# A change to a kernel

A Trainium2 kernel in Tile. Each change is traced through the code before it is run; then its result is given, and at the end why.

## The inputs

From the reference program:

~~~python
D_MODEL = 1024
BATCH = 1
SEQ = 2048
DEPTH = 1
CHUNK = 64
N_BRANCH = 4
BRANCH = D_MODEL // N_BRANCH
D_MIX = N_BRANCH * BRANCH
EPS = 1e-6
CONV_A_WIDTH = 3
CONV_A_GROUPS = 4
GLA_HEADS = 4
GLA_DK = BRANCH // 2
GLA_DV = BRANCH
GLA_GATE_RANK = 16
GLA_TAU = 16.0
POOL_WINDOWS = (2, 4, 8, 16)
POOL_GROUP = BRANCH // len(POOL_WINDOWS)
SSD_HEAD_DIM = 64
SSD_HEADS = BRANCH // SSD_HEAD_DIM
SSD_GROUPS = 2
SSD_STATE = 128
SSD_CONV = 4
SSD_XBC = BRANCH + 2 * SSD_GROUPS * SSD_STATE
PROJ_SPLITS = (BRANCH, BRANCH, BRANCH, BRANCH,
               GLA_DK, GLA_DK, GLA_DV, GLA_GATE_RANK, GLA_DV,
               BRANCH, BRANCH,
               BRANCH, SSD_XBC, SSD_HEADS)
D_PROJ = sum(PROJ_SPLITS)
kernel_name = 'hybrid_parallel_conv_gla_pool_ssd'
_first_inputs = setup_inputs
_narrow_inputs = setup_inputs
~~~

The reference program's inputs, by name, type and shape:

~~~text
x: float32 [1, 2048, 1024]
norm_w: float32 [1, 1024]
w_in: float32 [1, 1024, 3348]
conv_a_w: float32 [1, 3, 256]
gla_gate_w: float32 [1, 16, 128]
gla_gate_b: float32 [1, 128]
gla_norm_w: float32 [1, 64]
pool_w: float32 [1, 4, 64, 64]
pool_scale: float32 [1, 256]
ssd_conv_w: float32 [1, 4, 768]
ssd_conv_b: float32 [1, 768]
ssd_dt_bias: float32 [1, 4]
ssd_a_log: float32 [1, 4]
ssd_d: float32 [1, 4]
ssd_norm_w: float32 [1, 256]
w_out: float32 [1, 1024, 1024]
final_norm_w: float32 [1024]
~~~

## The kernel

This version passes the check below. Parts that the changes do not touch are left out, as marked.

~~~python
from contextlib import ExitStack
import numpy as np
import concourse.bass as bass
import concourse.tile as tile
from concourse import mybir
from concourse._compat import with_exitstack
F32 = mybir.dt.float32
F32R = mybir.dt.float32r
I32 = mybir.dt.int32
AF = mybir.ActivationFunctionType
ALU = mybir.AluOpType
PSUM = bass.MemoryType.PSUM
DRAM = bass.MemoryType.DRAM
P = 128
D = 1024
SEQ = 2048
KD = D // P
KH = KD // 2
CH = 64
SEG = 1024
NSEG = SEQ // SEG
HALF = 512
TT = SEG // P
NCS = SEG // CH
EPS = 1e-6
RS = -8192.0
NWARM = 4
NW = 20
NG = 10
TPT = 3
WINS = (2, 4, 8, 16)
KVN = 276
OFF = dict(a_h=0, a_b=256, a_c=512, a_z=768, q=1024, k=1152, v=1280, lr=1536, g_z=1552,
           p_u=1808, p_z=2064, s_z=2320, xs=2576, B=2832, C=3088, dt=3344)
PAIRS = ('qk', 'B', 'xs', 'C', 'a_h', 'a_c', 'a_b', 'a_z', 'p_u', 'p_z')
BLOCKS = [b for n in PAIRS if n != 'p_u' for b in ((('q', 0), ('k', 0)) if n == 'qk' else ((n, 0), (n, 1)))]
NBLK = len(BLOCKS)
PC = {}
_n = 0
for _name, _w in (('caw', 6), ('psc', 2), ('scw', 24), ('scb', 6), ('gnw', 1), ('snw', 2), ('dtb', 4), ('alog', 4),
                  ('dsk', 4), ('iw', 2), ('icnt', 32), ('up', 1), ('hm', 4), ('ind', 2), ('id', P), ('msk', P)):
    PC[_name] = _n
    _n += _w
NPAR = _n
# ... lines 45 to 51 stand in the diff
    ps = ctx.enter_context(tc.tile_pool(name="ps", bufs=4))
    pkv = ctx.enter_context(tc.tile_pool(name="pkv", bufs=1))
    pg = ctx.enter_context(tc.tile_pool(name="pg", bufs=NG))
    psm = ctx.enter_context(tc.tile_pool(name="psm", bufs=2))
    dr = ctx.enter_context(tc.tile_pool(name="dr", bufs=1, space=DRAM))
    ps_acc = ctx.enter_context(tc.tile_pool(name="ps_acc", bufs=4, space=PSUM))
    ps_tr = ctx.enter_context(tc.tile_pool(name="ps_tr", bufs=2, space=PSUM))
    ps_up = ctx.enter_context(tc.tile_pool(name="ps_up", bufs=2, space=PSUM))
    uid = [0]
    def nm(s):
        uid[0] += 1
        return f"{s}_{uid[0]}"
    def acc():
        return ps_acc.tile([P, 512], F32, tag="acc", name=nm("acc"))
    def tr(n="tr"):
        return ps_tr.tile([P, 512], F32, tag="tr", name=nm(n))
    def gen(n="g"):
        return pg.tile([P, 528], F32, tag="g", name=nm(n))
    def wt(n, dtype=F32R):
        return pw.tile([P, 512], dtype, tag="w", name=nm(n))
    def ht(n):
        return ph.tile([P, KH, HALF], F32R, tag="h", name=nm(n))
    def s8(n, shape):
        return ps.tile(shape, F32, tag="s", name=nm(n))
# ... lines 76 to 78 left out
    for _ in range(NWARM):
        pe.matmul(wp_[:, 0:256], lhsT=wz_[:, 0:P], rhs=wz_[:, 0:256], start=True, stop=True)
    nwt = cp.tile([P, KD], F32, name="nwt")
# ... lines 82 to 87 left out
    def pcol(name, i=0, n=1):
        return prm[:, PC[name] + i:PC[name] + i + n]
# ... lines 90 to 100 left out
    szd = dr.tile([SEQ // P, P, 512], F32, name="szd")
    wd = dr.tile([2, P, D], F32, name="wd")
    def rsqrt(ssq, inv, n, v=None):
        y = psm.tile([P, 16], F32, tag="ny", name=nm("ny"))[:, :n]
        a = psm.tile([P, 16], F32, tag="na", name=nm("na"), bufs=1)[:, :n]
        if v is None:
            v = psm.tile([P, 16], F32, tag="nv", name=nm("nv"), bufs=1)[:, :n]
            vec.tensor_scalar(v, ssq, inv, EPS, ALU.mult, ALU.add)
        vec.tensor_single_scalar(a.bitcast(I32), v.bitcast(I32), 1, ALU.logical_shift_right)
        vec.tensor_scalar(y.bitcast(I32), a.bitcast(I32), -1, 0x5f3759df, ALU.mult, ALU.add)
        for c in (3.0, 12.0, 768.0):
            if n == 1:
                vec.scalar_tensor_tensor(a, y, v, y, ALU.mult, ALU.mult)
            else:
                vec.tensor_tensor(a, y, v, ALU.mult)
                vec.tensor_tensor(a, a, y, ALU.mult)
            vec.scalar_tensor_tensor(y, a, c, y, ALU.subtract, ALU.mult)
        return y
    def split(raw, hi, lo):
        act.copy(hi, raw)
        vec.tensor_sub(lo, raw, hi.bitcast(F32))
    def split_w(raw, n=512):
        hi, lo = wt("wh")[:, :n], wt("wl")[:, :n]
        split(raw, hi, lo)
        return hi, lo
    queue = []
    chunks = [None]
    prep_ = [None]
    side = [None]
# ... lines 130 to 136 stand in the diff
            e[0] -= 1
            if e[0] <= 0:
                queue.remove(e)
                e[1]()
    def drain(g):
        if isinstance(g, list):
            slot, g = g, g[0]
            slot[0] = None
        for _ in g or ():
            pass
    def prep7(load, w7):
# ... lines 148 to 173 stand in the diff
            ks = slice(k * P, (k + 1) * P)
            for i, (a, b) in enumerate(((wh, hl), (wh, hh), (wl, hh))):
                pe.matmul(o[:, cs], lhsT=a[:, ks], rhs=b[:, k, cs], start=start and k == 0 and i == 0,
                          stop=k == KH - 1 and i == 2, skip_group_check=True)
# ... lines 178 to 211 stand in the diff
    def copy_(dst, o):
        act.copy(dst, o)
    def ev_copy(dst):
        return lambda o: act.copy(dst, o)
    def split_h(raw, k0=0, k1=KH, pair_=None):
        hi, lo = pair_ or (ht("hh"), ht("hl"))
        split(raw[:, k0:k1, :], hi[:, k0:k1, :], lo[:, k0:k1, :])
        return hi, lo
    def split_quarter(raw):
# ... lines 221 to 241 left out
    def row_scale(hf, rt):
        ssq = psm.tile([P, 4, 2], F32, tag="ssq", name=nm("ssq"))
        for j in range(4):
            for h in range(2):
                xk = gen("xk")[:, :512]
                sp.dma_start(xk, xtok[hf * 4 + j][:, h * 512:(h + 1) * 512])
                act.activation(xk, xk, AF.Square, accum_out=ssq[:, j, h:h + 1])
        sm = psm.tile([P, 4], F32, tag="sm", name=nm("sm"))
        vec.tensor_tensor(sm, ssq[:, :, 0], ssq[:, :, 1], ALU.add)
        rstd = rsqrt(sm, 1.0 / D, 4)
        vec.tensor_single_scalar(rt, rstd, 1.0 / RS, ALU.mult)
    def along_rows(cols):
        tp = tr()
        for j in range(4):
            pe.matmul(tp[:, j * P:(j + 1) * P], lhsT=cols[:, j:j + 1].to_broadcast([P, P]), rhs=ident,
                      start=True, stop=True)
        rb = gen("rb")[:, :512]
        act.copy(rb, tp)
        return rb
    def fold_pu(j):
        wt_ = [wt("wr", F32) for _ in range(2)]
        for h in range(2):
            sp.dma_start(wt_[h], wpu[j][:, h * 512:(h + 1) * 512])
        mix = gen("mix")[:, :P]
        sp.dma_start(mix, pw_[j])
        def fold(h):
            tp = tr()
            for i in range(4):
                pe.matmul(tp[:, i * P:(i + 1) * P], lhsT=wt_[h][:, i * P:(i + 1) * P], rhs=mix, start=True, stop=True)
            raw = gen("fw")[:, :512]
            act.copy(raw, tp)
            sp.dma_start(wd[j][:, h * 512:(h + 1) * 512], raw)
        later(2, lambda: fold(0))
        later(4, lambda: fold(1))
    last_exp = [None]
    def gate(f, kv):
        lp = tr()
        for j in range(4):
            pe.transpose(lp[0:16, j * P:(j + 1) * P], kv[:, f * 4 + j, 256:272], ident)
        rst = pg.tile([P, 528], F32R, tag="g", name=nm("rst"))[0:96, :512]
        pool.memset(rst.bitcast(F32), 1.0)
        act.copy(rst[0:16, :], lp[0:16, :])
        vec.tensor_sub(rst[32:48, :], lp[0:16, :], rst[0:16, :].bitcast(F32))
        act.copy(rst[64:80, :], lp[0:16, :])
        return rst
    def gate_decay(rsts, aG, es):
        ts_ = []
        after = None
        for rst in rsts:
# ... lines 291 to 293 left out
            after = act.activation(t, gp, AF.Abs)
            ts_.append((t, gp))
        with tc.issue_after(after.ins):
            after = act.preload_act_table_set("natural_log_exp_and_others")
        with tc.issue_after(after.ins):
# ... lines 299 to 302 left out
            for f, (t, gp) in enumerate(ts_):
                t3 = t.rearrange("p (c t) -> p c t", c=8)
# ... lines 305 to 314 left out
    def dt_chain(kv, wt_, aD):
        def t32(n):
            return psm.tile([P, TT, 4], F32, tag=n, name=nm(n), bufs=1)
        x, e, r, m, s2 = t32("d0"), t32("d1"), t32("d2"), t32("d3"), t32("d4")
# ... lines 319 to 331 left out
        vec.scalar_tensor_tensor(x, m, -1.0, ea.unsqueeze(1).to_broadcast([P, TT, 4]), ALU.mult, ALU.mult)
        later(2, lambda: dt_decay(x, m, wt_, aD))
    def dt_decay(x, m, wt_, aD):
        xf = x.rearrange("p a b -> p (a b)")
        sx = tr()
        pe.matmul(sx[:, 0:32], lhsT=msk, rhs=xf, start=True, stop=True)
        act.activation(wt_.rearrange("p a b -> p (a b)"), sx[:, 0:32], AF.Exp)
        vec.tensor_tensor(wt_, wt_, m, ALU.mult)
        tp = tr()
        for par_ in range(2):
# ... lines 342 to 348 stand in the diff
                pe.transpose(tp[:, j * P:(j + 1) * P], t[:, j * P:(j + 1) * P], ident)
            fn(tp)
# ... lines 351 to 362 stand in the diff
                    pe.matmul(o[h * 32:(h + 1) * 32, 0:CH], lhsT=kt[r, tt, h * 32:(h + 1) * 32],
                              rhs=kv[r, tt, h * CH:(h + 1) * CH], start=True, stop=True)
            for r, o in zip(rows, up):
                for g in range(2):
                    pe.matmul(o[:, CH + g * P:CH + (g + 1) * P], lhsT=bt[r, tt, g, :],
                              rhs=wx[r, g * P:(g + 1) * P], start=True, stop=True)
            return up
        def outputs(tt, st):
            oy = tr("oy")
            tok = [slice((2 * tt + i) * CH, (2 * tt + i + 1) * CH) for i in range(2)]
# ... lines 373 to 382 left out
        def advance(tt, i, up):
            c = 2 * tt + i
            vec.scalar_tensor_tensor(sg, sg, aG[:, c:c + 1], up[:, 0:CH], ALU.mult, ALU.add)
            sb = psm.tile([P, 4, CH], F32, tag="sb", name=nm("sb"))
            pool.tensor_tensor(sb, sg.unsqueeze(1).to_broadcast([P, 4, CH]),
                               pcol('hm', 0, 4).unsqueeze(2).to_broadcast([P, 4, CH]), ALU.mult)
            so = state['sd']
            sn = psm.tile([P, 256], F32, tag="sd", name=nm("sd"), bufs=2)
            vec.tensor_tensor(sn.rearrange("p (h c) -> p h c", h=4), so.rearrange("p (h c) -> p h c", h=4),
                              aD[:, i, tt, :].unsqueeze(2).to_broadcast([P, 4, CH]), ALU.mult)
            vec.tensor_tensor(sn, sn, up[:, CH:CH + 256], ALU.add)
# ... lines 394 to 433 stand in the diff
                pe.transpose(tp[:, b * P:(b + 1) * P], kv[:, tt, b * P:(b + 1) * P], ident)
            for b in range(2):
                pe.transpose(tp[:, (2 + b) * P:(3 + b) * P], xs[:, tt, b * P:(b + 1) * P], ident)
            y = gen("y")[:, :512]
            act.activation(y[:, 0:256], tp[:, 0:256], AF.Copy, scale=pcol('gnw'))
            for b in range(2):
                act.activation(y[:, (2 + b) * P:(3 + b) * P], tp[:, (2 + b) * P:(3 + b) * P], AF.Copy,
                               scale=pcol('snw', b))
# ... lines 442 to 450 stand in the diff
    QS = ((0, 0), (0, 1), (1, 0), (1, 1))
    def ssd_conv(s, name, i0, fin):
        xin = {q: gen("xin") for q in QS}
        body = {q: xin[q][:, 3:515] for q in QS}
        def conv(j, f):
            i = i0 + j
            x = xin[j, f]
            vec.tensor_copy(x[:, 0:3], xin[j, 0][:, 512:515] if f else halo_x[:, i, :])
            if f and s + 1 < NSEG:
                vec.tensor_copy(halo_x[:, i, :], x[:, 512:515])
            t = gen("t")[:, :512]
# ... lines 462 to 468 stand in the diff
        def ev21(o):
            act.copy(body[1, 0], o)
# ... lines 471 to 485 stand in the diff
        return ev_copy(q[:, 0:HALF]), lambda o: key(0, o), q[:, HALF:SEG], kd[1], copy_, copy_, done
    hs = {}
    def a_pair(s, name):
        if name == 'a_h':
            hs.update({q: gen("ah")[:, :512] for q in QS})
            return ev_copy(hs[0, 0]), ev_copy(hs[1, 0]), hs[0, 1], hs[1, 1], copy_, copy_, lambda j: None
        if name == 'a_c':
            us = {q: gen("u") for q in QS}
            body = {q: us[q][:, 2:514] for q in QS}
            def conv(j, f, o=None):
                u, t = us[j, f], hs[j, f]
                vec.tensor_copy(u[:, 0:2], us[j, 0][:, 512:514] if f else halo_u[:, j, :])
                vec.tensor_tensor(body[j, f], body[j, f] if o is None else o, t, ALU.mult)
# ... lines 499 to 511 stand in the diff
            if name == 'a_z':
                act.activation(b[q], b[q] if o is None else o, AF.Silu)
                o = None
            vec.tensor_tensor(hs[q], b[q] if o is None else o, hs[q], ALU.mult)
            if name == 'a_z':
                spill(s, q[1], q[0], hs[q])
        def done(j):
            if j != 1:
                mul((1, 1) if j == 0 else (0, 1))
        return lambda o: mul((0, 0), o), lambda o: mul((1, 0), o), b[0, 1], b[1, 1], copy_, copy_, done
    means = {}
    def pu_pair(s):
        xs_ = {q: gen("X") for q in QS}
        body = {q: xs_[q][:, 16:528] for q in QS}
        def win(j, f):
# ... lines 527 to 531 left out
            B = gen("B")
# ... lines 533 to 540 left out
            if s == 0 and f == 0:
                vec.tensor_tensor(A[:, 0:16], B[:, 16:32], pcol('icnt', 16 * j, 16), ALU.mult)
            vec.scalar_tensor_tensor(A[:, 16:528], B[:, 16:528], pcol('iw', j), X[:, 16:528], ALU.mult, ALU.subtract)
            if s == 0 and f == 0:
                vec.tensor_sub(A[:, 16:32], A[:, 0:16], X[:, 16:32])
        def ev11(o):
            act.copy(body[0, 0], o)
            win(0, 0)
        def ev21(o):
            act.copy(body[1, 0], o)
# ... lines 551 to 559 stand in the diff
        def mul(q, o=None):
            j, f = q
            act.activation(b[q], b[q] if o is None else o, AF.Silu)
            vec.scalar_tensor_tensor(b[q], means[q][:, 16:528], pcol('psc', j), b[q], ALU.mult, ALU.mult)
            spill(s, f, 4 + j, b[q])
        def done(j):
            if j != 1:
                mul((1, 1) if j == 0 else (0, 1))
        return lambda o: mul((0, 0), o), lambda o: mul((1, 0), o), b[0, 1], b[1, 1], copy_, copy_, done
# ... lines 569 to 583 left out
    def quarter(f, h):
        return raws.setdefault((f, h), s8("xq", [P, KH, HALF]))
    std = {}
    def prep_first(f, k0, k1, n):
        h = k0 // KH
        raw = quarter(f, h)
        if (f, h) not in std:
            std[f, h] = (ht("hh"), ht("hl"))
        for k in range(k0, k1, n):
            ks = slice(k % KH, k % KH + n)
            sp.dma_start(raw[:, ks, :], xT[f, :, k:k + n, :])
            for c in range(k, k + n):
                if c % 2 and f == 0 and c > 1:
                    act.activation(raw[:, c % KH, :], raw[:, c % KH, :], AF.Copy, scale=nwt[:, c:c + 1])
# ... lines 598 to 607 stand in the diff
        return split_w(raw)
    wk = []
    for k0, k1, n in ((0, 1, 1), (1, 2, 1), (2, 3, 1), (3, 4, 1), (4, 6, 2), (6, 8, 2)):
        prep_first(0, k0, k1, n)
        wk += [load_kv(k) for k in range(k0, k1)]
    sp.dma_start(prm, par)
    act.activation(ea, pcol('alog', 0, 4), AF.Exp)
    gst = cp.tile([96, P], F32R, name="gst")
    gw3 = gen()[0:96, 0:P]
    sp.dma_start(gw3, gw)
# ... lines 618 to 634 stand in the diff
            yield 1
    def split_gen(dst, i, raw):
        dst[i] = (ht("hh"), ht("hl"))
        for k in range(0, KH, 2):
            split_h(raw, k, k + 2, dst[i])
            yield 1
    def diff(eng, o, x, y, op=ALU.subtract):
        for k in range(0, KH, 2):
            eng.tensor_tensor(o[:, k:k + 2, :], x[:, k:k + 2, :], y[:, k:k + 2, :], op)
            yield 1
    def chain(*gs):
        for g in gs:
            yield from g
# ... lines 648 to 656 stand in the diff
            for f in range(2):
                rb = along_rows(rt[:, f, :])
                for h in range(2):
                    for k in range(0, KH, 2):
                        r = quarter(f, h)[:, k:k + 2, :]
                        vec.tensor_tensor(r, r, rb.unsqueeze(1).to_broadcast([P, 2, HALF]), ALU.mult)
                        yield 1
            for n, r in (('b11', b11), ('b21', b21), ('b22', b22)):
                yield from split_gen(H, n, r)
        else:
            H.update(b11=std[0, 0], b21=std[0, 1], b22=std[1, 1])
        yield from diff(vec, b11, b11, b12)
        yield from diff(pool, b12, b12, b22)
        yield from diff(vec, b22, b22, b11, ALU.add)
        yield from split_gen(H, 't2', b22)
        yield from diff(pool, b21, b21, b22)
        for n, r in (('t1', b11), ('t3', b12), ('t4', b21)):
            yield from split_gen(H, n, r)
    def wout_gen(H):
        b11, b12, b21, b22 = [quarter(c, h) for h in range(2) for c in range(2)]
        yield from split_gen(H, 'b11', b11)
        yield from diff(vec, b11, b11, b12)
        t2 = pkv.tile([P, KH, HALF], F32, tag="kv", name=nm("t2"))
        yield from diff(vec, t2, b22, b11, ALU.add)
        yield from diff(pool, b12, b12, b22)
        yield from split_gen(H, 't2', t2)
        yield from split_gen(H, 'b21', b21)
        yield from diff(pool, b21, b21, t2)
# ... lines 685 to 691 stand in the diff
        aD = psm.tile([P, 2, TT, 4], F32, tag="aD", name=nm("aD"), bufs=1)
        wt_ = psm.tile([P, TT, 4], F32, tag="wt", name=nm("wt"), bufs=1)
        es, rsts = [], []
        H = {}
        for f in range(2):
            if f and s == 0:
                for k in range(0, KD, 2):
                    prep_first(1, k, k + 2, 2)
            if f == 0:
                o = [acc() for _ in range(4)]
# ... lines 702 to 710 left out
            if f == 0:
                if s:
                    drain(half_gen(1))
            later(3, lambda f=f: rsts.append(gate(f, kv)))
        later(6, lambda: gate_decay(rsts, aG, es))
        later(7, lambda: dt_chain(kv, wt_, aD))
        wzt = [load_z(k) for k in range(KD)]
        side[0] = rows_gen(s, H)
        def spill_z(i, o):
            z = gen("z")[:, :512]
            act.copy(z, o)
            sp.dma_start(szd[s * TT + i], z)
        for tt in range(4):
# ... lines 724 to 730 stand in the diff
        for i in range(4):
            spill_z(4 + i, o[i])
        drain(side)
# ... lines 734 to 747 stand in the diff
            transposed(t, lambda tp: act.copy(xs[:, f * 4:f * 4 + 4, j * P:(j + 1) * P],
                                              tp.rearrange("p (a b) -> p a b", a=4)))
        def fin_C(j, f, t):
            act.activation(cc[:, j, f * HALF:(f + 1) * HALF], t, AF.Silu)
        def after_chunks(tt):
            if tt % 4 == 3:
                later(1, lambda: gate_outputs(s, tt // 4, kv, xs, rt))
        def consumers(name):
            if name == 'qk':
                return qk_pair(q, kt, es)
            if name in ('B', 'xs', 'C'):
                i0, fin = dict(B=(2, fin_B), xs=(0, fin_xs), C=(4, fin_C))[name]
                return ssd_conv(s, name, i0, fin)
            if name == 'p_u':
                return pu_pair(s)
            if name == 'p_z':
                return pz_pair(s)
# ... lines 765 to 777 stand in the diff
                    later(1, lambda: fold_pu(0))
                    later(6, lambda: fold_pu(1))
            if name == 'a_c' and s + 1 < NSEG:
                for f in range(2):
# ... lines 782 to 798 stand in the diff
        sp.dma_start(fw[c], fnw[:, c * 512:(c + 1) * 512].to_broadcast([P, 512]))
        vec.tensor_single_scalar(fw[c], fw[c], 1.0 / RS, ALU.mult)
    def square(r, x, sq, i, cs=slice(0, 512)):
        act.activation(x[:, cs], r, AF.Square, accum_out=sq[:, i:i + 1])
        if i == 0:
            vec.tensor_scalar(sq[:, 3:4], sq[:, 0:1], 1.0 / D, EPS, ALU.mult, ALU.add)
        else:
            vec.scalar_tensor_tensor(sq[:, 3:4], sq[:, i:i + 1], 1.0 / D, sq[:, 3:4], ALU.mult, ALU.add)
    def emit(tt, r, sq):
        rs = rsqrt(None, None, 1, v=sq[:, 3:4])
        for c in range(2):
            cs = slice(c * 512, (c + 1) * 512)
            vec.scalar_tensor_tensor(r[:, cs], r[:, cs], rs, fw[c], ALU.mult, ALU.mult)
            sp.dma_start(out[tt, :, cs], r[:, cs])
    def load_x(tt):
        xk = []
        for c in range(2):
            x = gen("xk")[:, :512]
            sp.dma_start(x, xtok[tt][:, c * 512:(c + 1) * 512])
            xk.append(x)
        return xk
# ... lines 820 to 856 stand in the diff
    c = np.ascontiguousarray
    x0 = np.asarray(x)[0]
    a = {}
    a['xtok'] = c(x0.reshape(SEQ // P, P, D))
    a['xT'] = c(x0.reshape(SEQ // HALF, HALF, KD, P).transpose(0, 3, 2, 1))
    w = np.asarray(w_in)[0]
    wk = np.concatenate([w[:, OFF['v']:OFF['lr'] + 16], w[:, OFF['dt']:OFF['dt'] + 4]], axis=1)
    a['wkv'] = c(wk.reshape(KD, P, KVN).transpose(1, 0, 2).reshape(P, KD * KVN))
    a['wpu'] = c(w[:, OFF['p_u']:OFF['p_u'] + 256].T.reshape(2, P, D))
# ... lines 866 to 886 left out
    for g, win in enumerate(WINS):
# ... lines 888 to 913 left out
def kernel(**inputs):
# ... lines 915 to 918 left out
    args = {k: nc.dram_tensor(f"in_{k}", v.shape, mybir.dt.from_np(v.dtype), kind="ExternalInput").ap()
# ... lines 920 to 925 left out
~~~

## The check

Each version is built for the chip and then run in the instruction-level simulator with its race detector on. The run must end, and the outputs must be finite and agree with the reference within bounds. A version can fail by a data race, a semaphore race, a deadlock, NaN or inf, wrong values, a read of memory that it has not written, or a refusal by the build. The simulator fills memory that was never written with NaN and refuses most reads of bytes that still belong to an earlier tile. Tile gives a tile its slot at its first write; tiles of one tag take their slots in the order in which the code first writes them, while other ready work may be reordered; a deadlock over slots is found when the kernel is built.

## Change 1, to the kernel above

~~~diff
--- before.py
+++ after.py
@@ -45,7 +45,25 @@
 @with_exitstack
 def tile_hybrid_trunk(ctx: ExitStack, tc: tile.TileContext, xtok, xT, wkv, wch, wpu, wz, wo, pw_, nw, par, gw, fnw, out):
     nc = tc.nc
-    vec, act, pe, sp, pool = nc.vector, nc.scalar, nc.tensor, nc.sync, nc.gpsimd
+    strict = [False]
+    class Ordered:
+        def __init__(self, eng):
+            self.eng, self.last = eng, None
+        def __getattr__(self, name):
+            def call(*args, **kw):
+                f = getattr(self.eng, name)
+                if not strict[0]:
+                    self.last = None
+                    return f(*args, **kw)
+                if self.last is None:
+                    r = f(*args, **kw)
+                else:
+                    with tc.issue_after(self.last):
+                        r = f(*args, **kw)
+                self.last = r.ins
+                return r
+            return call
+    vec, act, pe, sp, pool = [Ordered(e) for e in (nc.vector, nc.scalar, nc.tensor, nc.sync, nc.gpsimd)]
     cp = ctx.enter_context(tc.tile_pool(name="cp", bufs=1))
     ph = ctx.enter_context(tc.tile_pool(name="ph", bufs=14))
     pw = ctx.enter_context(tc.tile_pool(name="pw", bufs=NW))
@@ -130,7 +148,7 @@
     def later(n, fn):
         queue.append([n, fn])
     def tick():
-        for g in (chunks, prep_, side):
+        for g in (chunks, prep_, side, side if not strict[0] else [None]):
             if g[0] is not None and next(g[0], 0) == 0:
                 g[0] = None
         for e in list(queue):
@@ -148,26 +166,19 @@
         a11, a12, a21, a22 = [wt("wr", F32) for _ in range(4)]
         load(a11, a12, a21, a22)
         yield 1
-        w7.append(split_w(a11))
+        w7['a11'] = split_w(a11)
         s1 = wt("ws", F32)
         pool.tensor_add(s1, a21, a22)
         s2 = wt("ws", F32)
         pool.tensor_add(s2, s1, a11)
-        yield 1
-        w7.append(split_w(s2))
         pool.tensor_add(a21, a21, a11)
         yield 1
-        w7.append(split_w(a12))
-        yield 1
-        w7.append(split_w(a21))
+        w7['a12'] = split_w(a12)
         pool.tensor_add(a12, a12, s2)
         yield 1
-        w7.append(split_w(s1))
-        yield 1
-        w7.append(split_w(a22))
-        yield 1
-        w7.append(split_w(a12))
-        yield 1
+        for n, r in (('s2', s2), ('s1', s1), ('s3', a21), ('a22', a22), ('s4', a12)):
+            w7[n] = split_w(r)
+            yield 1
     def mm12(o, w, h, start, cs=slice(0, 512)):
         (wh, wl), (hh, hl) = w, h
         for k in range(KH):
@@ -178,34 +189,34 @@
     ahead = [None]
     def first7(w7, H):
         a = acc()
-        mm12(a, w7[0], H['b11'], True)
+        mm12(a, w7['a11'], H['b11'], True)
         ahead[0] = a
-        tick()
     def pair7(w7, H, ev11, ev21, d12, d22, cp2, cp3, done, after=None):
         a = ahead[0]
         b = acc()
         act.activation(b, a, AF.Copy, scale=-1.0)
-        mm12(b, w7[1], H['t2'], False)
+        mm12(b, w7['s2'], H['t2'], False)
         cp2(d12, b)
         tick()
-        mm12(a, w7[2], H['b21'], False)
+        mm12(a, w7['a12'], H['b21'], False)
         ev11(a)
         tick()
-        mm12(b, w7[3], H['t3'], False)
+        e = acc()
+        mm12(e, w7['s1'], H['t1'], True)
+        tick()
+        mm12(b, w7['s3'], H['t3'], False)
         cp3(d22, b)
-        tick()
-        e = acc()
-        mm12(e, w7[4], H['t1'], True)
         vec.tensor_sub(d22, d22, e)
         done(0)
         tick()
-        mm12(b, w7[5], H['t4'], False)
+        if after is not None:
+            after()
+            tick()
+        mm12(b, w7['a22'], H['t4'], False)
         ev21(b)
         done(1)
         tick()
-        if after is not None:
-            after()
-        mm12(e, w7[6], H['b22'], False)
+        mm12(e, w7['s4'], H['b22'], False)
         vec.tensor_sub(d12, e, d12)
         done(2)
         tick()
@@ -342,7 +353,7 @@
             pe.matmul(tp[:, par_ * 32:par_ * 32 + 32], lhsT=pcol('ind', par_).to_broadcast([P, P]), rhs=xf,
                       start=True, stop=True)
         last_exp[0] = act.activation(aD.rearrange("p a b c -> p (a b c)"), tp[:, 0:64], AF.Exp)
-    def transposed(t, fn, lag=4):
+    def transposed(t, fn, lag=2):
         def go():
             tp = tr()
             for j in range(4):
@@ -351,12 +362,13 @@
         later(lag, go)
     def chunk_loop(kv, kt, q, aG, aD, bt, xs, wt_, cc, after):
         rows = (slice(0, CH), slice(CH, P))
-        def update(tt):
+        def inputs(tt):
             wx = psm.tile([P, 4, CH], F32, tag="wx", name=nm("wx"), bufs=2)
             x4 = xs[:, tt, :].rearrange("p (h c) -> p h c", h=4)
             pool.tensor_tensor(wx, x4, wt_[:, tt, :].unsqueeze(2).to_broadcast([P, 4, CH]), ALU.mult)
             pool.tensor_tensor(x4, x4, pcol('dsk', 0, 4).unsqueeze(2).to_broadcast([P, 4, CH]), ALU.mult)
-            wx = wx.rearrange("p h c -> p (h c)")
+            return wx.rearrange("p h c -> p (h c)")
+        def update(tt, wx):
             up = [ps_up.tile([P, 512], F32, tag="up", name=nm("up")) for _ in range(2)]
             for r, o in zip(rows, up):
                 for h in range(4):
@@ -394,40 +406,51 @@
             state['sd'] = sn
             return sb.rearrange("p a b -> p (a b)"), sn
         st = None
+        wx = inputs(0)
+        yield 1
         for tt in range(TT):
+            yield 1
             if tt:
                 outputs(tt - 1, st)
-            ups = update(tt)
+            yield 1
+            ups = update(tt, wx)
+            if tt + 1 < TT:
+                wx = inputs(tt + 1)
             st = [advance(tt, i, ups[i]) for i in range(2)]
-            for _ in range(TPT):
-                yield 1
+            yield 1
+        yield 1
         outputs(TT - 1, st)
     def gate_outputs(s, f, kv, xs, rt):
         ts4 = range(f * 4, f * 4 + 4)
         so = psm.tile([P, 4, 4], F32, tag="so", name=nm("so"), bufs=1)
         sy = psm.tile([P, 4], F32, tag="sy", name=nm("sy"))
-        szs = []
-        for i, tt in enumerate(ts4):
+        ro = []
+        szs = {}
+        def squares(i, tt):
             sq = gen("sq")[:, :256]
             act.activation(sq, kv[:, tt, 0:256], AF.Square)
             vec.tensor_reduce(so[:, i, :], sq.rearrange("p (h c) -> p h c", h=4), mybir.AxisListType.X, ALU.add)
-        ro = rsqrt(so.rearrange("p a b -> p (a b)"), 1.0 / CH, 16)
-        vec.tensor_single_scalar(ro, ro, 1.0 / RS, ALU.mult)
+        def scales_():
+            ro.append(rsqrt(so.rearrange("p a b -> p (a b)"), 1.0 / CH, 16))
+            vec.tensor_single_scalar(ro[0], ro[0], 1.0 / RS, ALU.mult)
+        def fetch(i, tt):
+            szs[i] = gen("sz")[:, :512]
+            sp.dma_start(szs[i], szd[s * TT + tt])
         def gated(i, tt):
-            sz = gen("sz")[:, :512]
-            sp.dma_start(sz, szd[s * TT + tt])
+            sz = szs[i]
             act.activation(sz, sz, AF.Silu, scale=1.0 if s else rt[:, f, i:i + 1])
             oc = kv[:, tt, 0:256]
             o4 = oc.rearrange("p (h c) -> p h c", h=4)
-            vec.tensor_tensor(o4, o4, ro[:, 4 * i:4 * i + 4].unsqueeze(2).to_broadcast([P, 4, CH]), ALU.mult)
+            vec.tensor_tensor(o4, o4, ro[0][:, 4 * i:4 * i + 4].unsqueeze(2).to_broadcast([P, 4, CH]), ALU.mult)
             vec.tensor_tensor(oc, oc, sz[:, 0:256], ALU.mult)
             vec.tensor_tensor(xs[:, tt, :], xs[:, tt, :], sz[:, 256:512], ALU.mult)
-            act.activation(sz[:, 256:512], xs[:, tt, :], AF.Square, accum_out=sy[:, i:i + 1])
+        def sums(i, tt):
+            act.activation(szs[i][:, 256:512], xs[:, tt, :], AF.Square, accum_out=sy[:, i:i + 1])
         def finish():
             ry = rsqrt(sy, 1.0 / 256, 4)
             for i, tt in enumerate(ts4):
                 vec.tensor_scalar(xs[:, tt, :], xs[:, tt, :], ry[:, i:i + 1], 1.0 / RS, ALU.mult, ALU.mult)
-                later(1 + i, lambda tt=tt: to_mix(tt))
+                later(3 + i, lambda tt=tt: to_mix(tt))
         def to_mix(tt):
             tp = tr()
             for b in range(2):
@@ -442,9 +465,13 @@
             y3 = y.rearrange("p (b n) -> p b n", b=4)
             sp.dma_start(yd[s * TT + tt, :, 2:4, :], y3[:, 0:2, :])
             sp.dma_start(yd[s * TT + tt, :, 6:8, :], y3[:, 2:4, :])
+        later(3, scales_)
         for i, tt in enumerate(ts4):
-            later(1 + i, lambda i=i, tt=tt: gated(i, tt))
-        later(6, finish)
+            later(1 + i // 2, lambda i=i, tt=tt: squares(i, tt))
+            later(1 + i, lambda i=i, tt=tt: fetch(i, tt))
+            later(4 + i, lambda i=i, tt=tt: gated(i, tt))
+            later(5 + i, lambda i=i, tt=tt: sums(i, tt))
+        later(9, finish)
     def spill(s, f, blk, y):
         t0 = s * TT + f * 4
         sp.dma_start(yd[t0:t0 + 4, :, blk, :].rearrange("t p n -> p t n"), y.rearrange("p (t n) -> p t n", t=4))
@@ -462,7 +489,7 @@
             act.activation(t, x[:, 3:515], AF.Identity, bias=pcol('scb', i), scale=pcol('scw', 4 * i + 3))
             for k in (2, 1, 0):
                 vec.scalar_tensor_tensor(t, x[:, k:k + 512], pcol('scw', 4 * i + k), t, ALU.mult, ALU.add)
-            fin(j, f, t)
+            later(1, lambda: fin(j, f, t))
         def ev11(o):
             act.copy(body[0, 0], o)
             conv(0, 0)
@@ -471,15 +498,15 @@
             conv(1, 0)
         def done(j):
             if j == 1:
-                conv(1, 1)
+                later(2, lambda: conv(1, 1))
             elif j == 2:
-                conv(0, 1)
+                later(2, lambda: conv(0, 1))
         return ev11, ev21, body[0, 1], body[1, 1], copy_, copy_, done
     def qk_pair(q, kt, es):
         kd = [gen("kd")[:, :512] for _ in range(2)]
         def key(f, o):
             vec.tensor_tensor(kd[f], o, es[f], ALU.mult)
-            transposed(kd[f], lambda tp: act.copy(kt[:, f * 4:f * 4 + 4, :], tp.rearrange("p (a b) -> p a b", a=4)))
+            transposed(kd[f], lambda tp: act.copy(kt[:, f * 4:f * 4 + 4, :], tp.rearrange("p (a b) -> p a b", a=4)), 2)
         def done(j):
             if j == 0:
                 key(1, kd[1])
@@ -499,13 +526,15 @@
                 if f and s + 1 < NSEG:
                     vec.tensor_copy(halo_u[:, j, :], u[:, 512:514])
                 act.activation(t, u[:, 2:514], AF.Copy, scale=pcol('caw', 3 * j + 2))
-                for k in (1, 0):
-                    vec.scalar_tensor_tensor(t, u[:, k:k + 512], pcol('caw', 3 * j + k), t, ALU.mult, ALU.add)
+                def taps():
+                    for k in (1, 0):
+                        vec.scalar_tensor_tensor(t, u[:, k:k + 512], pcol('caw', 3 * j + k), t, ALU.mult, ALU.add)
+                later(1, taps)
             def done(j):
                 if j == 1:
-                    conv(1, 1)
+                    later(1, lambda: conv(1, 1))
                 elif j == 2:
-                    conv(0, 1)
+                    later(1, lambda: conv(0, 1))
             return (lambda o: conv(0, 0, o), lambda o: conv(1, 0, o), body[0, 1], body[1, 1], copy_, copy_, done)
         b = {q: gen("b")[:, :512] for q in QS if q[1] or name == 'a_z'}
         def mul(q, o=None):
@@ -551,9 +580,9 @@
             win(1, 0)
         def done(j):
             if j == 1:
-                win(1, 1)
+                later(2, lambda: win(1, 1))
             elif j == 2:
-                win(0, 1)
+                later(2, lambda: win(0, 1))
         return ev11, ev21, body[0, 1], body[1, 1], copy_, copy_, done
     def pz_pair(s):
         b = {q: gen("pz")[:, :512] for q in QS}
@@ -598,10 +627,12 @@
                 else:
                     vec.tensor_scalar_mul(raw[:, c % KH, :], raw[:, c % KH, :], nwt[:, c:c + 1])
             split_h(raw, k % KH, k % KH + n, std[f, h])
-    def load_kv(k):
+    def fetch_kv(k):
         raw = wt("wr", F32)[:, :KVN]
         sp.dma_start(raw, wkv[:, k * KVN:(k + 1) * KVN])
-        return split_w(raw, KVN)
+        return raw
+    def load_kv(k):
+        return split_w(fetch_kv(k), KVN)
     def load_z(k):
         raw = wt("wr", F32)
         sp.dma_start(raw, wz[k])
@@ -618,17 +649,26 @@
     vec.tensor_copy(gst, gw3)
     vec.tensor_sub(gst[64:96, :], gw3[64:96, :], gst[64:96, :].bitcast(F32))
     scales = {}
+    def ahead_of(n, loads, uses):
+        for i in range(len(uses) + n):
+            if i < len(loads):
+                loads[i]()
+            if i >= n:
+                uses[i - n]()
+                yield 1
     def next_rows(s):
-        for f in range(2):
-            rb = along_rows(scales[2 * s + f])
-            for h in range(2):
-                raw = quarter(f, h)
-                for k in range(0, KH, 2):
-                    sp.dma_start(raw[:, k:k + 2, :], xT[2 * s + f, :, h * KH + k:h * KH + k + 2, :])
-                    for c in (k, k + 1):
-                        vec.scalar_tensor_tensor(raw[:, c, :], raw[:, c, :], nwt[:, h * KH + c:h * KH + c + 1], rb,
-                                                 ALU.mult, ALU.mult)
-                    yield 1
+        rb = {}
+        def load(f, h, k):
+            if h == 0 and k == 0:
+                rb[f] = along_rows(scales[2 * s + f])
+            sp.dma_start(quarter(f, h)[:, k:k + 2, :], xT[2 * s + f, :, h * KH + k:h * KH + k + 2, :])
+        def use(f, h, k):
+            raw = quarter(f, h)
+            for c in (k, k + 1):
+                vec.scalar_tensor_tensor(raw[:, c, :], raw[:, c, :], nwt[:, h * KH + c:h * KH + c + 1], rb[f],
+                                         ALU.mult, ALU.mult)
+        parts = [(f, h, k) for f in range(2) for h in range(2) for k in (0, 2)]
+        return ahead_of(2, [lambda q=q: load(*q) for q in parts], [lambda q=q: use(*q) for q in parts])
     def next_wout():
         for c, h in ((0, 0), (1, 0), (1, 1), (0, 1)):
             sp.dma_start(quarter(c, h), wo[c, h])
@@ -648,9 +688,9 @@
     def half_gen(f):
         return chain(*[split_gen(std, (f, h), quarter(f, h)) for h in range(2)])
     def kv_gen(wk):
-        for k in range(KD):
-            wk.append(load_kv(k))
-            yield 1
+        raws_ = []
+        return ahead_of(3, [lambda k=k: raws_.append(fetch_kv(k)) for k in range(KD)],
+                        [lambda k=k: wk.append(split_w(raws_[k], KVN)) for k in range(KD)])
     def rows_gen(s, H):
         b11, b12, b21, b22 = [quarter(f, h) for h in range(2) for f in range(2)]
         if s == 0:
@@ -685,7 +725,7 @@
         for n, r in (('t3', b12), ('t1', b11), ('t4', b21), ('b22', b22)):
             yield from split_gen(H, n, r)
     wk_next = []
-    w7_next = []
+    Hw = {}
     for s in range(NSEG):
         kv = pkv.tile([P, TT, KVN], F32, tag="kv", name=nm("kv"))
         aG = psm.tile([P, NCS], F32, tag="aG", name=nm("aG"), bufs=1)
@@ -724,7 +764,7 @@
             o = acc()
             block_tok([std[0, 0], std[0, 1]], tt, wzt, o)
             spill_z(tt, o)
-        w7 = []
+        w7 = {}
         prep_[0] = prep7(load_pair(PAIRS[0]), w7)
         o = [acc() for _ in range(4)]
         outer4([std[1, 0], std[1, 1]], wzt, 512, o)
@@ -734,14 +774,14 @@
         drain(prep_)
         std.clear()
         raws.clear()
+        strict[0] = True
         kq = s8("kq", [P, 2, SEG])
         kt, q = kq[:, 0, :].rearrange("p (t c) -> p t c", t=TT), kq[:, 1, :]
         bt = s8("bt", [P, TT, 2, P])
         xs = s8("xs", [P, TT, 256])
         cc = s8("cc", [P, 2, SEG])
         def fin_B(j, f, t):
-            with tc.issue_after(last_exp[0].ins):
-                act.activation(t, t, AF.Silu)
+            act.activation(t, t, AF.Silu)
             transposed(t, lambda tp: act.copy(bt[:, f * 4:f * 4 + 4, j, :], tp.rearrange("p (a b) -> p a b", a=4)))
         def fin_xs(j, f, t):
             act.activation(t, t, AF.Silu)
@@ -765,13 +805,15 @@
             return a_pair(s, name)
         first7(w7, H)
         for n, name in enumerate(PAIRS):
-            w_next, wk, Hw = [], [], {}
+            w_next, wk = {}, []
             if n + 1 < len(PAIRS):
                 prep_[0] = prep7(load_pair(PAIRS[n + 1]), w_next)
             elif s + 1 < NSEG:
                 prep_[0] = kv_gen(wk)
             else:
                 prep_[0] = prep7(load_rows(0), w_next)
+            if w_next is not None and not (n + 1 == len(PAIRS) and s + 1 < NSEG):
+                next(prep_[0])
             if name == 'a_h':
                 chunks[0] = chunk_loop(kv, kt, q, aG, aD, bt, xs, wt_, cc, after_chunks)
                 if s + 1 < NSEG:
@@ -782,17 +824,20 @@
                     scales[2 * s + 2 + f] = psm.tile([P, 4], F32, tag="rt2", name=nm("rt2"))
                     later(1 + 4 * f, lambda f=f: row_scale(2 * s + 2 + f, scales[2 * s + 2 + f]))
             if name == 'p_u':
-                side[0] = next_rows(s + 1) if s + 1 < NSEG else next_wout()
+                if s + 1 < NSEG:
+                    later(2, lambda: side.__setitem__(0, next_rows(s + 1)))
+                else:
+                    later(2, lambda: side.__setitem__(0, next_wout()))
             if name == 'p_z':
                 drain(side)
                 side[0] = half_gen(0) if s + 1 < NSEG else wout_gen(Hw)
             def after():
-                drain(prep_)
-                if w_next:
-                    first7(w_next, H if n + 1 < len(PAIRS) else Hw)
-            pair7(w7, H, *consumers(name), after=after)
+                first7(w_next, H if n + 1 < len(PAIRS) else Hw)
+            pair7(w7, H, *consumers(name), after=after if n + 1 < len(PAIRS) or s + 1 == NSEG else None)
+            drain(prep_)
             w7 = w_next
         drain(side)
+        strict[0] = s + 1 == NSEG
     NTT = SEQ // P
     fw = [gen("fw")[:, :512] for _ in range(2)]
     for c in range(2):
@@ -820,37 +865,52 @@
     def sqt():
         return psm.tile([P, 4], F32, tag="sq", name=nm("sq"), bufs=4)
     H = Hw
+    class Rows:
+        def __init__(self, tt):
+            self.tt = tt
+            self.x = [load_x(tt + i) for i in range(2)]
+            self.sq = [sqt() for _ in range(2)]
+        def take(self):
+            r2 = s8("r2", [P, 2, D])
+            self.rows = [r2[:, i, :] for i in range(2)]
+            self.r = [[r2[:, i, c * 512:(c + 1) * 512] for c in range(2)] for i in range(2)]
+        def ev11(self, o):
+            vec.tensor_tensor(self.r[0][0], o, self.x[0][0], ALU.add)
+            square(self.r[0][0], self.x[0][0], self.sq[0], 0)
+        def ev21(self, o):
+            vec.tensor_tensor(self.r[1][0], o, self.x[1][0], ALU.add)
+            square(self.r[1][0], self.x[1][0], self.sq[1], 1)
+        def cp2(self, d, o):
+            vec.scalar_tensor_tensor(d, o, 1.0, self.x[0][1], ALU.mult, ALU.subtract)
+        def cp3(self, d, o):
+            vec.tensor_tensor(d, o, self.x[1][1], ALU.add)
+        def done(self, j):
+            if j == 0:
+                square(self.r[1][1], self.x[1][1], self.sq[1], 0)
+            elif j == 1:
+                later(2, lambda: emit(self.tt + 1, self.rows[1], self.sq[1]))
+            else:
+                square(self.r[0][1], self.x[0][1], self.sq[0], 1)
+                if self.tt + 2 < NTT:
+                    later(3, lambda: emit(self.tt, self.rows[0], self.sq[0]))
+                else:
+                    emit(self.tt, self.rows[0], self.sq[0])
+    rows = Rows(0)
     for tt in range(0, NTT, 2):
-        w_next = []
+        w_next = {}
+        nxt = []
         if tt + 2 < NTT:
             prep_[0] = prep7(load_rows(tt + 2), w_next)
-        r2 = s8("r2", [P, 2, D])
-        xa, xb = load_x(tt), load_x(tt + 1)
-        sa, sb_ = sqt(), sqt()
-        r = [[r2[:, i, c * 512:(c + 1) * 512] for c in range(2)] for i in range(2)]
-        def ev11(o):
-            vec.tensor_tensor(r[0][0], o, xa[0], ALU.add)
-            square(r[0][0], xa[0], sa, 0)
-        def ev21(o):
-            vec.tensor_tensor(r[1][0], o, xb[0], ALU.add)
-            square(r[1][0], xb[0], sb_, 1)
-            emit(tt + 1, r2[:, 1, :], sb_)
-        def cp2(d, o):
-            vec.scalar_tensor_tensor(d, o, 1.0, xa[1], ALU.mult, ALU.subtract)
-        def cp3(d, o):
-            vec.tensor_tensor(d, o, xb[1], ALU.add)
-        def done(j):
-            if j == 0:
-                square(r[1][1], xb[1], sb_, 0)
-            elif j == 2:
-                square(r[0][1], xa[1], sa, 1)
-                emit(tt, r2[:, 0, :], sa)
-        def after():
-            drain(prep_)
-            if w_next:
-                first7(w_next, H)
-        pair7(w7, H, ev11, ev21, r[0][1], r[1][1], cp2, cp3, done, after=after)
+            next(prep_[0])
+            later(3, lambda: nxt.append(Rows(tt + 2)))
+        rows.take()
+        pair7(w7, H, rows.ev11, rows.ev21, rows.r[0][1], rows.r[1][1], rows.cp2, rows.cp3, rows.done,
+              after=(lambda: first7(w_next, H)) if tt + 2 < NTT else None)
+        drain(prep_)
         w7 = w_next
+        rows = nxt[0] if nxt else None
+    while queue:
+        tick()
 def _pack(x, norm_w, w_in, conv_a_w, gla_gate_w, gla_gate_b, gla_norm_w, pool_w, pool_scale, ssd_conv_w, ssd_conv_b,
           ssd_dt_bias, ssd_a_log, ssd_d, ssd_norm_w, w_out, final_norm_w):
     f = np.float32
~~~

### Trace

Step 1. The hunks, in order.
- Header: `Ordered` wraps the five engines. While `strict[0]` holds, each call gets an edge behind that engine's previous call.
- `tick`: a second `side` resume, outside strict only.
- `prep7`, `first7`, `pair7`: `w7` becomes a dict (tag `w`, 20 slots). The order of products changes (tag `acc`, 4 banks), and `after` gets its own tick.
- `transposed`: lag 4 to 2 (tag `tr`).
- `chunk_loop`: `inputs` is split from `update` (tag `wx`, 2 slots), with more yields.
- `gate_outputs`: work is spread over `later` calls (tag `g`, 10 slots; writes `xs`, `kv`).
- `ssd_conv`, `a_pair`, `pu_pair`: more `later`; `qk_pair`: lag 2 passed to `transposed`.
- `fetch_kv`, `ahead_of`, `next_rows`, `kv_gen`: loads run 2 or 3 ahead of uses (tags `w`, `s`).
- Segment loop: `strict[0] = True` before `kq`, `bt`, `xs`, `cc` (tag `s`, 4 slots). `side` is set through `later(2, ...)` at `p_u`. `strict` is reassigned at segment end.
- Tail: class `Rows`, delayed emits, final `while queue`.

Step 2. `Ordered`. `self.last = r.ins` needs a return value with `.ins`; the passing code already uses `after.ins` and `last_exp[0].ins` for ACT calls. Outside strict, `self.last = None` drops stale predecessors. In strict mode the scheduler cannot move a ready VectorE instruction ahead of an earlier blocked one. So a slot wait now blocks everything later on that engine.

Step 3. `acc` banks. Does `pair7` exceed 4? It holds `a`, `b`, `e`, then the next `a` inside `after()`: four. The next `b` needs the first `a`, whose last reader `ev11(a)` is far behind. Four banks are enough.

Step 4. `w` slots. At pair start `a11` is consumed, so 12 split tiles are live, and `next(prep_[0])` adds 4 raws: 16. Tick 1 has freed 2 (`s2`) and adds `a11`'s pair, `s1` and `s2`: 18. Tick 2 frees 2 and the raw `a11` and adds 2: 17. Later ticks fall toward 12, under 20. `prep7` has one `next` and seven resumes: `a11`, `a12`, `s2`, `s1`, `s3`, `a22`, `s4`. `after()` reads `w_next['a11']`, written in tick 1. Every key exists before its reader.

Step 5. Are `cc` and `xs` filled before the chunk loop reads them? For pair C, `done(2)` queues `conv(0, 1)` with lag 2 before the last tick. It runs in `a_h` tick 1, and `fin` in tick 2, writing the second half of `cc[:, 0]`. `outputs(4)` is the first reader of that half, at resume 3+3·5 = 18. For pair xs, `conv(0, 1)` runs in C tick 1, `fin` in tick 2 and the transpose in tick 4, before `a_h`. The writes come first.

Step 6. Chunk loop timing. `pair7` with `after` has 7 ticks. `mm12` and the new `first7` have none. `chunks[0]` is set at `a_h`; number ticks from there: `a_h` 1–7, `a_c` 8–14, `a_b` 15–21, `a_z` 22–28, `p_u` 29–35, `p_z` from 36. Resume 1 runs `inputs(0)`. `update(tt, wx)` runs in resume 4+3tt, `outputs(tt - 1, st)` in 3+3tt. So `update(7)` is in 25, resume 26 only yields, and `outputs(TT - 1, st)` is in 27. `wx` holds at most 2 tiles, since `update(tt)` is written before `inputs(tt + 1)`.

Step 7. `gate_outputs`. The body of `outputs` is partly left out, but `after` has no user in the printed `update` or `advance`, so `outputs` must be its caller. For f=1 this comes in tick 27. `later(1, ...)` is appended in the generator part of the tick, so the queue part of tick 27 runs it. Its own entries start counting in tick 28: squares 28, 28, 29, 29; fetch 28–31; `scales_` 30; gated 31–34; sums 32–35; `later(9, finish)` in tick 36; `to_mix` by `later(3 + i, ...)` in 39–42. Reads follow writes: `ro` is appended in 30 and first read in 31. But `xs` stays in use until `to_mix(7)`, in tick 42 or later.

Step 8. Who wants the slot of `xs`? Pool `ps` has `bufs=4`, and `s8` always uses tag `s`. `kq`, `bt`, `xs`, `cc` hold all four. `next_rows(1)` in segment 0 writes four quarters: (0,0), (0,1), (1,0), (1,1). `setdefault` creates spare tile objects on repeat calls, but those are never written and take no slot. `kq` and `cc` have their last use in `outputs(7)`, tick 27, and `bt` in `update(7)`, tick 25, so three quarters fit. The fourth needs `xs` released.

Step 9. When is the fourth quarter touched? `later(2, lambda: side.__setitem__(...))` fires in the queue part of tick 30, so `side` is resumed in ticks 31–35, five times. With n=2, resume 1 runs loads 0, 1, 2 and use 0; resume 5 runs load 6 and use 4. Load 6 is part (1,1,0), the first write of quarter (1,1): an SP DMA in tick 35. At the start of `p_z`, before tick 36, `drain(side)` traces load 7 and uses 5, 6, 7.

Step 10. Does anything break the circle? Use 6 is `vec.scalar_tensor_tensor(raw[:, c, :], ...)` and waits for load 6. Load 6 waits for a slot, which only `xs` can give. `xs` is released after `to_mix(7)`, queued from `finish`, which first writes `vec.tensor_scalar(xs[:, tt, :], ...)` on VectorE. `finish` is traced in tick 36, behind use 6, and `strict[0]` is True here, so its VectorE calls carry a chain of edges back to use 6. The circle is: use 6 → load 6 → slot of `xs` → transposes of `to_mix` → `finish` on VectorE → use 6. Nothing closes this suspicion. The kernel before the change had no such edges, so `finish` could run while the quarter waited.

Step 11. Could a tick offset rescue it? `finish` would have to precede use 6, and every `to_mix` would have to precede use 6 as well where they share an engine chain. `finish` misses by one tick. Even with it earlier, `kv_gen`'s first load is traced in tick 36 behind load 6 on SP, and its ACT split precedes the ACT copies of `to_mix` (39–42). The two `tr` slots need those copies before the third transpose group can start. A second circle stands.

Step 12. Segment 1 and tail, briefly. `next_wout` writes its fourth quarter near tick 34, again before `xs` is free, with `prep7` loads behind it on SP. This is the same kind of hazard, met later. `Rows` takes `r2` from four slots; its `emit` lags of 2 and 3 fit.

Step 13. Weighing. The circle in segment 0 does not depend on timing: it consists of a slot count, data dependences and same-engine edges. No value is computed wrongly before it, and no unordered access was found. The forecast is a deadlock over the `s` slots, reported while the kernel is built.

Verdict before the run: it deadlocks (chance of passing: 8 in 100).

### Result

The version deadlocked.

~~~text
DeadlockException: Deadlock detected!
Tile xq_618_3150 (needed by I-3151, InstDMACopy from kernel.py::62) is waiting for a slot of tag 's' of pool 'ps' (bufs=4); all of that tag's slots are held by xq_594_3019, xq_596_3023, xq_608_3086, xs_193_1026.
If the tiles on a line above must be live at the same time, raise bufs= for their tag or give some of them another tag.
  line 982, in kernel: with tile.TileContext(nc) as tc:
~~~

## Trying a fix

Steps 9 to 11 found it: `xq_618_3150` is quarter (1,1), `I-3151` its load 6; `xq_594_3019`, `xq_596_3023`, `xq_608_3086` and `xs_193_1026` fill `bufs=4`. `p_z` must trace without engine edges, in both segments, so `finish` and `to_mix` can pass the waiting quarter.

~~~diff
--- before.py
+++ after.py
@@ -807,4 +807,5 @@
         for n, name in enumerate(PAIRS):
             w_next, wk = {}, []
+            strict[0] = name != 'p_z'
             if n + 1 < len(PAIRS):
                 prep_[0] = prep7(load_pair(PAIRS[n + 1]), w_next)
~~~

Use 6, `finish`, `kv_gen` and `to_mix` are now traced without edges, so `xs` can be released while load 6 waits; segment 1's `load_rows(0)` is covered too. Earlier pairs and the tail stay ordered. In `p_z`, `tick` resumes `side` twice, which the `h` slots admit. Segment 0's `to_mix(7)` falls past the six ticks of `p_z`, into the next segment beside the new `kv`. That and a hidden tail fault are the risks; a pass is likelier than not. Chance of passing: 68 in 100.

The patched version passed the check.

The pass bears out the cause: with the edges gone from `p_z`, `xs` is released and the patch cures the fault for the check. It was not run on a chip. "`p_z` must trace without engine edges, in both segments" goes too far: tracing `to_mix(7)` ahead of load 6 would also break segment 0's circle, and segment 1's hazard was never run alone. Given up is the change's order within `p_z`.

## Why change 1 failed

The deciding rule: when all slots of a tag are held, the only release may not be ordered behind the write that waits for a slot. The slot count comes from pool `ps`; the order comes from the `issue_after` edges that `Ordered` adds while `strict[0]` holds. The message names slots and holders; the circle comes from the code. Before the change these lines had no such edges.

On a chip. The build stops while the instructions are being ordered, so no program exists and nothing reaches a chip.

On a chip. The build stops while the instructions are being ordered, so no program exists and nothing reaches a chip.

The trace in hindsight. The forecast was right. Steps 8 to 10 decided it. Step 4 is false for pair `a_h` of segment 0: "adds `a11`'s pair, `s1` and `s2`: 18" leaves out the two `wt("wr", F32)` tiles that `fold_pu(0)` writes in the same tick, so the count is 20, exactly `NW`. Steps 7 and 8 rested on the left-out body of `outputs`; the message bears out that three slots were freed and that of `xs` was not. The second circle of step 11 and the hazard of step 12 were not run alone; the patched version takes the edges of `p_z` from both.

To carry over. When a change forces program order on each engine, check every first write that must wait for a slot: the instructions that release that slot, and those that they wait for, must not be traced behind the waiting write, or behind a user of its tile, on the same engine.
